# A change to a kernel

A Trainium2 kernel in Tile. Each change is traced through the code before it is run; then its result is given, and at the end why.

## The reference

~~~python
import math
import jax, jax.numpy as jnp
from jax import lax
import numpy as np
D_MODEL = 1024
BATCH = 1
SEQ = 2048
DEPTH = 1
D_MIX = D_MODEL
D_POOL = D_MIX // 2
D_SSM = D_MIX - D_POOL
POOL_WINDOWS = (2, 4, 8, 16)
N_POOL_GROUPS = len(POOL_WINDOWS)
POOL_GROUP = D_POOL // N_POOL_GROUPS
SSM_GROUP = 16
N_SSM_GROUPS = D_SSM // SSM_GROUP
SSM_STATE = 64
D_FF = -(-8 * D_MODEL // (3 * 256)) * 256
RMS_EPS = 1e-6
DT_MIN = 1e-3
DT_MAX = 1e-1
kernel_name = "hybrid_pool_s5_parallel_heads"
def rmsnorm(x, g):
    xf = x.astype(jnp.float32)
    y = xf * lax.rsqrt(jnp.mean(xf * xf, axis=-1, keepdims=True) + RMS_EPS)
    return y.astype(x.dtype) * g
def pool_mixer(u, w_pool, scale):
    b, l, _ = u.shape
    ug = u.astype(jnp.float32).reshape(b, l, N_POOL_GROUPS, POOL_GROUP)
    cs = jnp.cumsum(ug, axis=1)
    n_pos = jnp.arange(1, l + 1, dtype=jnp.float32)
    diffs = []
    for gi, w in enumerate(POOL_WINDOWS):
        c = cs[:, :, gi]
        lagged = jnp.pad(c, ((0, 0), (w, 0), (0, 0)))[:, :l]
        mean = (c - lagged) / jnp.minimum(n_pos, float(w))[None, :, None]
        diffs.append(mean - ug[:, :, gi])
    d = jnp.stack(diffs, axis=2)
    y = jnp.einsum('blgc,gcd->blgd', d, w_pool.astype(jnp.float32)).reshape(b, l, D_POOL)
    return (y * scale.astype(jnp.float32)).astype(u.dtype)
def _complex_affine_combine(e1, e2):
    a1r, a1i, b1r, b1i = e1
    a2r, a2i, b2r, b2i = e2
    ar = a2r * a1r - a2i * a1i
    ai = a2r * a1i + a2i * a1r
    br = a2r * b1r - a2i * b1i + b2r
    bi = a2r * b1i + a2i * b1r + b2i
    return ar, ai, br, bi
def ssm_mixer(u, lam_re, lam_im, log_dt, b_re, b_im, c_re, c_im, d_skip, w_glu, b_glu):
    f32 = jnp.float32
    bsz, l, _ = u.shape
    ug = u.astype(f32).reshape(bsz, l, N_SSM_GROUPS, SSM_GROUP)
    lr, li = lam_re.astype(f32), lam_im.astype(f32)
    dt = jnp.exp(log_dt.astype(f32))[:, None]
    mag = jnp.exp(lr * dt)
    abar_r = mag * jnp.cos(li * dt)
    abar_i = mag * jnp.sin(li * dt)
    den = lr * lr + li * li
    nr, ni = abar_r - 1.0, abar_i
    coef_r = (nr * lr + ni * li) / den
    coef_i = (ni * lr - nr * li) / den
    br, bi = b_re.astype(f32), b_im.astype(f32)
    bbar_r = coef_r[..., None] * br - coef_i[..., None] * bi
    bbar_i = coef_r[..., None] * bi + coef_i[..., None] * br
    bu_r = jnp.einsum('blgh,gph->blgp', ug, bbar_r)
    bu_i = jnp.einsum('blgh,gph->blgp', ug, bbar_i)
    a_r = jnp.broadcast_to(abar_r, (1, l, N_SSM_GROUPS, SSM_STATE))
    a_i = jnp.broadcast_to(abar_i, (1, l, N_SSM_GROUPS, SSM_STATE))
    _, _, s_r, s_i = lax.associative_scan(_complex_affine_combine, (a_r, a_i, bu_r, bu_i), axis=1)
    y = (jnp.einsum('blgp,ghp->blgh', s_r, c_re.astype(f32))
         - jnp.einsum('blgp,ghp->blgh', s_i, c_im.astype(f32))
         + d_skip.astype(f32) * ug).reshape(bsz, l, D_SSM)
    y = jax.nn.gelu(y)
    y = y * jax.nn.sigmoid(y @ w_glu.astype(f32) + b_glu.astype(f32))
    return y.astype(u.dtype)
def swiglu(h, w_gate, w_up, w_down):
    return (jax.nn.silu(h @ w_gate) * (h @ w_up)) @ w_down
def setup_inputs(seed: int = 0) -> dict:
    key = jax.random.key(seed)
    ks = jax.random.split(key, 24)
    f32 = jnp.float32
    nrm = lambda k, s, sc: jax.random.normal(k, s, f32) * sc
    res_scale = (2 * DEPTH) ** -0.5
    n_idx = jnp.arange(SSM_STATE, dtype=f32)
    lam_re = -0.5 + nrm(ks[5], (DEPTH, N_SSM_GROUPS, SSM_STATE), 0.01)
    lam_im = math.pi * n_idx[None, None, :] + nrm(ks[6], (DEPTH, N_SSM_GROUPS, SSM_STATE), 0.01)
    log_dt = jax.random.uniform(ks[7], (DEPTH, N_SSM_GROUPS), f32, math.log(DT_MIN), math.log(DT_MAX))
    return {
        "x": nrm(ks[0], (BATCH, SEQ, D_MODEL), 1.0),
        "norm_mix": 1.0 + nrm(ks[1], (DEPTH, D_MODEL), 0.02),
        "w_in": nrm(ks[2], (DEPTH, D_MODEL, D_MIX), D_MODEL ** -0.5),
        "w_pool": nrm(ks[3], (DEPTH, N_POOL_GROUPS, POOL_GROUP, POOL_GROUP), POOL_GROUP ** -0.5),
        "pool_scale": 1.0 + nrm(ks[4], (DEPTH, D_POOL), 0.02),
        "lam_re": lam_re,
        "lam_im": lam_im,
        "log_dt": log_dt,
        "b_re": nrm(ks[8], (DEPTH, N_SSM_GROUPS, SSM_STATE, SSM_GROUP), (2 * SSM_GROUP) ** -0.5),
        "b_im": nrm(ks[9], (DEPTH, N_SSM_GROUPS, SSM_STATE, SSM_GROUP), (2 * SSM_GROUP) ** -0.5),
        "c_re": nrm(ks[10], (DEPTH, N_SSM_GROUPS, SSM_GROUP, SSM_STATE), (2 * SSM_STATE) ** -0.5),
        "c_im": nrm(ks[11], (DEPTH, N_SSM_GROUPS, SSM_GROUP, SSM_STATE), (2 * SSM_STATE) ** -0.5),
        "d_skip": nrm(ks[12], (DEPTH, N_SSM_GROUPS, SSM_GROUP), 1.0),
        "w_glu": nrm(ks[13], (DEPTH, D_SSM, D_SSM), D_SSM ** -0.5),
        "b_glu": nrm(ks[14], (DEPTH, D_SSM), 0.01),
        "w_out": nrm(ks[15], (DEPTH, D_MIX, D_MODEL), D_MIX ** -0.5 * res_scale),
        "norm_ffn": 1.0 + nrm(ks[16], (DEPTH, D_MODEL), 0.02),
        "w_gate": nrm(ks[17], (DEPTH, D_MODEL, D_FF), D_MODEL ** -0.5),
        "w_up": nrm(ks[18], (DEPTH, D_MODEL, D_FF), D_MODEL ** -0.5),
        "w_down": nrm(ks[19], (DEPTH, D_FF, D_MODEL), D_FF ** -0.5 * res_scale),
        "norm_final": 1.0 + nrm(ks[20], (D_MODEL,), 0.02),
    }
def reference(x, norm_mix, w_in, w_pool, pool_scale, lam_re, lam_im, log_dt, b_re, b_im,
              c_re, c_im, d_skip, w_glu, b_glu, w_out, norm_ffn, w_gate, w_up, w_down,
              norm_final):
    h = x
    for i in range(DEPTH):
        u = rmsnorm(h, norm_mix[i]) @ w_in[i]
        u_pool, u_ssm = u[..., :D_POOL], u[..., D_POOL:]
        y_pool = pool_mixer(u_pool, w_pool[i], pool_scale[i])
        y_ssm = ssm_mixer(u_ssm, lam_re[i], lam_im[i], log_dt[i], b_re[i], b_im[i],
                          c_re[i], c_im[i], d_skip[i], w_glu[i], b_glu[i])
        h = h + jnp.concatenate([y_pool, y_ssm], axis=-1) @ w_out[i]
        h = h + swiglu(rmsnorm(h, norm_ffn[i]), w_gate[i], w_up[i], w_down[i])
    return rmsnorm(h, norm_final)
_drawn_inputs = setup_inputs
def setup_inputs(seed=0):
    import zlib
    import numpy as np
    out = dict(_drawn_inputs(seed))
    spreads = {}
    factors = {'norm_mix': 5.755,
     'pool_scale': 6.846,
     'lam_re': 64.0,
     'lam_im': 43.616,
     'log_dt': 44.56,
     'b_re': 61.28,
     'b_im': 62.256,
     'c_re': 62.248,
     'c_im': 61.488,
     'b_glu': 200.0,
     'norm_ffn': 16.771,
     'norm_final': 25.868}
    for name, (base, spread) in spreads.items():
        noise = np.random.default_rng([zlib.crc32(name.encode()), seed]).standard_normal(out[name].shape)
        drawn = base * np.exp(spread * noise) if base else spread * noise
        out[name] = __import__('jax').numpy.asarray(drawn.astype(out[name].dtype))
    for name, factor in factors.items():
        out[name] = (out[name] * factor).astype(out[name].dtype)
    return out
~~~

## The kernel

This version passes the check below. Parts that the changes do not touch are left out, as marked.

~~~python
import math
import re
from collections import deque
from contextlib import ExitStack
import numpy as np
import concourse.bass as bass
import concourse.tile as tile
from concourse import mybir
from concourse._compat import with_exitstack
from concourse.masks import make_identity
F32 = mybir.dt.float32
F32R = mybir.dt.float32r
I32 = mybir.dt.int32
ALU = mybir.AluOpType
ACTF = mybir.ActivationFunctionType
MUL, ADD, SUB = ALU.mult, ALU.add, ALU.subtract
D = 1024
KD = D // 128
FF = 2816
NF = FF // 128
# ... lines 21 to 34 stand in the diff
PK = {3: 3, 2: 3}
LD, LC, FW, GW, FB = 9, 5, 1.0, 1.0, 3.0
SLOT = re.compile(r"([bstp]\d+)_\d+")
MAGIC = 12582912.0
class Slots:
    def __init__(self, pool, tag, n):
        self.pool, self.free_ids, self.of = pool, deque(f"{tag}{i}" for i in range(n)), {}
        self.count = 0
        self.ready = lambda tag, chunks: 0.0
    def soonest(self):
        return min(((self.ready(t, range(4)), i) for i, t in enumerate(self.free_ids)), default=(1e9, 0))
    def __call__(self, shape, dt=F32):
        if not self.free_ids:
            raise RuntimeError("no free slot")
        i = self.soonest()[1]
        tag = self.free_ids[i]
        del self.free_ids[i]
        self.count += 1
        t = self.pool.tile(shape, dt, tag=tag, name=f"{tag}_{self.count}")
        self.of[id(t)] = (tag, t)
        return t
    def free(self, *ts):
        for t in ts:
            tag, _ = self.of.pop(id(t))
            self.free_ids.append(tag)
    def left(self):
        return len(self.free_ids)
class Units:
    def __init__(self, small, big, quad):
        self.small, self.big, self.quad, self.most, self.used, self.quads = small, big, quad, 0, 0, False
        self.spare, self.of = {F32: [], F32R: []}, {}
    def left(self):
        other = min(len(s) for s in self.spare.values())
        return (self.small.left() + other + 2 * min(self.most - self.used, self.big.left())
                + (4 * self.quad.left() if self.quads else 0))
    def __call__(self, shape, dt=F32):
        spare = self.spare[dt]
        old = min(((p[2].ready(p[2].of[id(p[0])][0], (p[1],)), i) for i, p in enumerate(spare)), default=(1e9, 0))
        pool = self.quad if self.quads and self.quad.left() else self.big if self.used < self.most else None
        new = pool.soonest()[0] + 1.0 if pool else 1e9
        few = self.small.soonest()[0]
        if min(old[0], few, new) == 1e9:
            raise RuntimeError("no free unit")
        if few <= min(old[0], new):
            return self.small(shape, dt)
        if new < old[0]:
            n = 4 if pool is self.quad else 2
            self.used += pool is self.big
# ... lines 83 to 91 left out
    def free(self, *us):
        for u in us:
            if id(u) in self.small.of:
                self.small.free(u)
                continue
            _, part, dt = self.of.pop(id(u))
            t, _, pool, n = part
            rest = [s for s in self.spare[dt] if s[0] is not t]
            if len(self.spare[dt]) - len(rest) == n - 1:
                self.spare[dt] = rest
                pool.free(t)
                self.used -= pool is self.big
            else:
                self.spare[dt].append(part)
class Flow:
    BACK = 4.0
    def __init__(self, nc):
        self.nc, self.now, self.sides = nc, 0.0, []
# ... lines 110 to 120 left out
    def when(self, *aps):
        return max(self.wrote.get(k, 0.0) for ap in aps for k in self._keys(ap))
# ... lines 123 to 151 left out
    def stt(self, e, out, a, s, b, op0, op1):
        self.eng(e).scalar_tensor_tensor(out=out, in0=a, scalar=s, in1=b, op0=op0, op1=op1)
        self._go(e, out, a, s, b)
# ... lines 155 to 157 left out
    def act(self, out, a, func=ACTF.Copy, **kw):
        self.nc.scalar.activation(out=out, in_=a, func=func, **kw)
        self._go("a", out, a)
# ... lines 161 to 170 left out
        self.now = t + us
        self._end(self.now, 0.2, out, ins)
    def dma(self, dst, src):
# ... lines 174 to 182 left out
        for k in self._keys(src):
            self.read[k] = max(self.read.get(k, 0.0), t + DS)
    def read_of(self, ap):
        return max(self.read.get(k, 0.0) for k in self._keys(ap))
    def side(self, gen, kind="v"):
        s = [self.now, gen, kind]
        self.sides.insert(0 if kind is None else len(self.sides), s)
        return s
# ... lines 191 to 198 left out
    def _step(self, s):
# ... lines 200 to 202 left out
        except StopIteration:
            self.sides.remove(s)
    def poll(self):
        for s in list(self.sides):
            n, t0 = 0, self.now
            while s in self.sides and s[0] <= self.now and n < 4 and self.now < t0 + 2.0:
# ... lines 209 to 212 left out
    def drain(self, s):
        n = 0
        while s in self.sides:
# ... lines 216 to 219 left out
    def until(self, cond):
        n = 0
        while not cond():
# ... lines 223 to 230 left out
def hybrid_kernel(ctx: ExitStack, tc: tile.TileContext, x4, win, wpl, wglu, wout, wg, wu, wd, vecs, pinv,
# ... lines 232 to 236 left out
    dpool = ctx.enter_context(tc.tile_pool(name="dram", bufs=1, space=bass.MemoryType.DRAM))
    B, S = Slots(spool, "b", NB_), Slots(spool, "s", NS_)
    T = Units(Slots(spool, "t", NT_), S, B)
    PS = Slots(ppool, "p", 8)
    fl = Flow(nc)
    B.ready = S.ready = T.small.ready = lambda tag, chunks: max(
        [fl.now] + [max(fl.read.get((tag, c), 0.0), fl.wrote.get((tag, c), 0.0)) for c in chunks])
    tt, ts, stt, cp, act, mm = fl.tt, fl.ts, fl.stt, fl.cp, fl.act, fl.mm
# ... lines 245 to 255 left out
    gmix, gffn, gfin = vec[:, 0:8], vec[:, 8:16], vec[:, 16:24]
# ... lines 257 to 259 left out
    hs = [[dpool.tile([128, 2, 512], F32, name=f"hs{t}_{q}") for q in range(4)] for t in range(4)]
    hp = [[dpool.tile([128, 2, 512], F32, name=f"hp{t}_{q}") for q in range(4)] for t in range(4)]
    bs_ = [[dpool.tile([128, 2, 512], F32, name=f"bn{t}_{q}") for q in range(4)] for t in range(4)]
# ... lines 263 to 265 left out
    def load(dst, src):
        fl.dma(dst, src)
    def split(raw, hi, lo, g=None, e="v"):
# ... lines 269 to 271 left out
        else:
            act(hi, raw, scale=g)
            stt(e, lo, raw, g, hi.bitcast(F32), MUL, SUB)
# ... lines 275 to 286 left out
    def rsqrt_cols(parts, idx, c0=0, c1=512, keep=False):
        parts = parts if isinstance(parts, list) else [parts]
        ps = bank()
# ... lines 290 to 303 left out
        for i in range(3):
            tt("v", h, y, y, MUL)
            tt("v", h, h, a, MUL)
            stt("v", rstd[:, idx, js] if i == 2 else y, h, 1.5, y, ADD, MUL)
# ... lines 308 to 315 left out
        ps = bank()
# ... lines 317 to 323 left out
    def x_load(key, tb, q):
        need(1)
        xraw[key, tb, q] = S([128, 2, 512])
        load(xraw[key, tb, q], x4[tb][:, 2 * q:2 * q + 2, :])
# ... lines 328 to 340 left out
    def w_load(m):
        need(1)
        wraw[m] = S([128, 8, 128])
        load(wraw[m], win[m])
    def w_split(m, now=False):
# ... lines 346 to 356 left out
        else:
            fl.side(low(), None)
# ... lines 359 to 364 left out
        ps = yield from rbank(tb)
# ... lines 366 to 369 left out
    def a_unit(key, tb, m, ps, last, after_q=None):
# ... lines 371 to 404 left out
    def pool_unit(gi, half):
# ... lines 406 to 408 left out
        for l in range(gi + 1):
            s = 1 << l
            yield from room(1, 3)
# ... lines 412 to 428 left out
        stt("v", cur, u, -float(w), cur, MUL, ADD)
        S.free(u)
        yield
        yield from room(2, 2)
# ... lines 433 to 438 left out
    def pool_all(half, first):
        while not first():
            yield fl.now + 0.5
        for gi in (3, 2, 1, 0):
            while ("u", gi, half) not in ut:
# ... lines 444 to 449 left out
    def turns(*gs):
        gs = list(gs)
        while gs:
# ... lines 453 to 502 left out
    def ssm_params():
# ... lines 504 to 506 left out
        load(W[:, 0:3, :], prm[:, :, 0:16])
        load(raw[:, 0:2], bep)
# ... lines 509 to 511 left out
        for e in range(2):
            for r in range(2):
                load(cc[64 * e:64 * e + 64, r], cg[64 * e:64 * e + 64, r ^ e, e])
        ds = cpool.tile([16, 32], F32, name="ds")
        load(ds, dsk)
# ... lines 517 to 603 left out
    def room(n, keep):
        while S.left() < n + keep:
            yield fl.now + 0.5
    def banks(n):
        while PS.left() < n + 2:
            yield fl.now + 0.5
    mats, tabs, made, lane_at = {}, {}, set(), [0]
    def ssm_table(s, keep):
        yield from room(1, keep)
# ... lines 613 to 617 left out
        for n in (16, 32, 64, 128):
# ... lines 619 to 622 left out
            for i, k in ((0, b), (1, a)):
                for q in range(2):
                    stt("v", tab[:, i, q, n:2 * n], tab[:, 1 - i, q, 0:n], asn[:, 1, 2 * s + q, k:k + 1],
# ... lines 626 to 628 left out
    def ssm_build(b, e, keep):
        yield from room(3, keep)
# ... lines 631 to 657 left out
        yield from room(2, keep)
# ... lines 659 to 669 left out
        yield from room(2, keep)
# ... lines 671 to 674 left out
        ps = bank(), bank()
# ... lines 676 to 691 left out
        for j in range(8):
            r = 7 - j
            load(T0[r * 16:(r + 1) * 16, :, 16 * j:128], X[:, :, 0:128 - 16 * j])
# ... lines 695 to 698 left out
    def ssm_load_u(b):
        while B.left() < 1 or usn[b] < 4:
# ... lines 701 to 703 left out
        for j in range(8):
            r = 7 - j
            load(U[r * 16:(r + 1) * 16], v[j])
        yield fl.now + (12 if b == 0 else 5)
        Ut[b] = U
    def ssm_in(s):
        b, half = divmod(s, 2)
        while b not in mats or b not in Ut:
# ... lines 712 to 723 left out
    def ssm_out(s, st):
# ... lines 725 to 728 left out
        ps = bank(), bank()
# ... lines 730 to 744 left out
        made.add(s)
# ... lines 746 to 749 left out
    def ssm_lane(keep):
        for s in range(8):
# ... lines 752 to 754 left out
            while s not in tabs or s not in vin:
                yield fl.now + 0.5
            yield from room(3, keep)
# ... lines 758 to 769 left out
            if s < 7:
                fl.side(ssm_in(s + 1), None)
# ... lines 772 to 789 left out
            o = fl.side(ssm_out(s, st), None)
            o[0] = fl.t["v"] + 0.5
    def ssm_store(b):
# ... lines 793 to 795 left out
        for j in range(8):
            load(v[j], U[j * 16:(j + 1) * 16])
        B.free(U)
    def ssm_tables(keep, first):
        for s in range(first, 8, 2):
            while s >= lane_at[0] + TB:
                yield fl.now + 0.5
            yield from ssm_table(s, keep)
    def ssm_prep(e, keep, prep):
        yield from ssm_params()
        for i in range(2):
            prep.append(fl.side(ssm_tables(1, i)))
            fl.sides.insert(0, fl.sides.pop())
        for b in range(4):
            while len(mats) > 1:
# ... lines 811 to 813 left out
        while any(p in fl.sides for p in prep[1:]):
            yield fl.now + 0.5
        S.free(ss["asc"])
    def ssm_io():
        for b in range(4):
            yield from ssm_load_u(b)
            if b:
                while not {2 * b - 2, 2 * b - 1} <= made:
                    yield fl.now + 0.5
                yield from ssm_store(b - 1)
        while not {6, 7} <= made:
# ... lines 825 to 827 left out
    def a1_done(n, tb, mi, ps):
        late.append((tb, mi, ps))
# ... lines 830 to 833 left out
    def a1_flush(n):
        while late and (late[0][0] in Rt or len(late) > n):
# ... lines 836 to 839 left out
    def a1_out(tb, mi, ps):
# ... lines 841 to 843 left out
        fl.side(u_store(tb, mi, st), None)
    def u_store(tb, mi, st):
        yield fl.when(st) - 0.2
        load(us[mi][:, 4 * (tb % 2):4 * (tb % 2) + 4, tb // 2, :], st.rearrange("p (j c) -> p j c", j=4))
# ... lines 848 to 865 left out
    def main():
        hooks = {}
        def at(tb, mi, f, *a):
            hooks.setdefault((tb, mi), []).append(lambda: f(*a))
        T.most = 4
        w_load(4)
        load(vec, vecs)
# ... lines 873 to 876 left out
        load(pin, pinv)
# ... lines 878 to 882 left out
        st_side[ORD[1][0]] = fl.side(stats_x(ORD[1][0]), None)
# ... lines 884 to 887 left out
        for n in range(4):
# ... lines 889 to 891 left out
            if n:
                tb = ORD[1][n]
                hooks.setdefault((n, 0), []).insert(0, lambda tb=tb: st_side.__setitem__(tb, fl.side(stats_x(tb), None)))
        prep, ssm = [], []
        at(0, 1, lambda: prep.append(fl.side(ssm_prep("v", BK, prep))))
        for i in range(4):
            at(3, i, w_load, 3 - i)
        def wpl_load():
            wplt["w"] = T([128, 4, 128])
            load(wplt["w"], wpl)
# ... lines 902 to 914 left out
        at(2, 0, lambda: fl.side(turned(), None))
        at(3, 3, lambda: (ssm.extend([fl.side(ssm_io(), None), fl.side(ssm_lane(LK))]), fl.sides.insert(0, fl.sides.pop())))
# ... lines 917 to 919 left out
        for tb in KEEP:
            for q in range(4):
                xhl[2, tb, q] = xhl.pop((1, tb, q))
        for tb in range(3):
            if tb + 1 in KEEP:
                continue
# ... lines 926 to 929 left out
        def wo_load(half, i):
            t = wr[half, i] = S([128, 2, 4, 128])
            for k in range(2):
                load(t[:, k], wout[2 * i + k][:, 4 * half:4 * half + 4, :])
        def wo_split(half, i):
# ... lines 935 to 938 left out
            else:
                while "t" not in wplt:
# ... lines 941 to 955 left out
        def gl_load(i):
            wr["g", i] = S([128, 2, 4, 128])
            for k in range(2):
                load(wr["g", i][:, k], wglu[2 * i + k])
# ... lines 960 to 966 left out
        def y_load(tb, i):
            t = yr[tb, i] = S([128, 2, 512])
            for k in range(2):
                load(t[:, k].rearrange("p (j c) -> p j c", j=4),
# ... lines 971 to 974 left out
        ht, hin = {}, set()
        def h_load(tb, q):
            ht[tb, q] = S([128, 2, 512])
            load(ht[tb, q], x4[tb][:, 2 * q:2 * q + 2, :])
            if (tb, q) in kept:
                hx[tb, q] = S([128, 2, 512])
                load(hx[tb, q], hp[tb][q])
        def glu(tb):
# ... lines 983 to 988 left out
            for m in range(4):
# ... lines 990 to 1003 left out
                todo.append((m, sg))
# ... lines 1005 to 1013 left out
        def y_ssm(tb, keep=2):
            while ssm[0] in fl.sides:
                yield fl.now + 0.5
            yield from room(2, keep)
            for i in (2, 3):
                y_load(tb, i)
            for i in (2, 3):
                yield fl.when(yr[tb, i]) - 0.2
                yield from room(2, keep)
# ... lines 1023 to 1025 left out
        def h_in(tb, keep=2):
            for q in range(4):
                yield from room(2, keep)
                while (tb, 2 * q) in early and (tb, q) not in kept:
                    yield fl.now + 0.5
                h_load(tb, q)
            for q in range(4):
                if (tb, q) in hx:
                    yield fl.when(ht[tb, q], hx[tb, q]) - 0.2
                    t = hx.pop((tb, q))
                    tt("v", ht[tb, q], ht[tb, q], t, ADD)
                    S.free(t)
                hin.add((tb, q))
        hacc = {}
        def w_part(tb, m, ks, ps):
            for k in ks:
                hi, lo = (t[:, m % 2, k % 4, :] for t in wo[k // 4, m // 2])
                if k < 4:
                    a, b = (t[:, 4 * (tb % 2):4 * (tb % 2) + 4, :].rearrange("p j c -> p (j c)") for t in ph[k, tb // 2])
                else:
                    a, b = (t[:, k % 2, :] for t in yh[tb, k // 2])
                mm(ps, hi, a, k == ks[0], False)
                mm(ps, hi, b, False, False)
                mm(ps, lo, a, False, k == ks[-1])
                if k % 2:
                    yield
        def h_add(tb):
            if (tb, "n") in hacc:
                acc, sq = hacc.pop((tb, "n"))
                tt("v", acc, acc, sq, ADD)
                T.free(sq)
        def h_sq(tb, m):
            sq = T([128, 512])
            act(sq, ht[tb, m // 2][:, m % 2, :], ACTF.Square)
            h_add(tb)
            if m < 2:
                hacc[tb, m] = sq
            elif m == 6:
                tt("v", hacc[tb, 1], hacc[tb, 1], hacc[tb, 0], ADD)
                T.free(hacc.pop((tb, 0)))
                hacc[tb, "n"] = (hacc[tb, 1], sq)
            else:
                hacc[tb, "n"] = (hacc[tb, 1 if m == 7 else m % 2], sq)
        def w_done(tb, m, ps):
            fl.until(lambda: (tb, m // 2) in hin)
            hq = ht[tb, m // 2][:, m % 2, :]
            tt("v", hq, ps, hq, ADD)
            PS.free(ps)
            h_sq(tb, m)
        def h_finish(tb):
# ... lines 1076 to 1099 stand in the diff
            for n, t in enumerate(todo + [None]):
                while n > 4 and not over and (ssm[1] in fl.sides or (1, 3) not in kept):
                    yield fl.now + 0.5
                if t is not None:
                    yield from room(1, 2)
                    gl_load(t[1]) if t[0] == "g" else wo_load(*t)
                if n:
                    t = todo[n - 1]
                    yield fl.now + 1.5
                    yield from room(2, 2)
                    if t[0] == "g":
                        yield from gl_split(t[1])
                    else:
                        yield from wo_split(*t)
        at(WAT[0], WAT[1], lambda: (start.append(fl.side(b_weights(), "w")), fl.sides.insert(1, fl.sides.pop())))
        start = []
        pool_sides.append(fl.side(pool_all(0, lambda: True)))
        fl.sides.insert(0, fl.sides.pop())
        pool_sides.append(fl.side(pool_all(1, lambda: (0, PF) in early or over)))
        fl.sides.insert(1, fl.sides.pop())
        yield from phase_a(2, (3, 2, 1, 0), a2_done, hooks)
        for m in range(4):
            S.free(*whl.pop(m))
        def h_keep(tb, q):
            t = hx.pop((tb, q))
            yield fl.when(t) - 0.2
            load(hp[tb][q], t)
            S.free(t)
            kept.add((tb, q))
        start += [fl.side(y_ssm(0, 0), "w")]
        ysm, hin0 = start[1], []
        go = lambda c: (fl.until(lambda: c() or ysm not in fl.sides), c() and ysm in fl.sides)[1]
        for tb, q in ((tb, q) for tb in range(4) for q in range(4)):
            if (tb, q) == HI:
                hin0.append(fl.side(h_in(0, HK0)))
            if not go(lambda: (tb < 3 or ssm[1] not in fl.sides) and S.left() > 2
                      and all((g, tb // 2) in ph for g in range(4))):
                break
            hx[tb, q] = S([128, 2, 512])
            for m in (2 * q, 2 * q + 1):
                fl.until(lambda: (0, q) in wo)
                ps = bank()
                yield from w_part(tb, m, range(4), ps)
                act(hx[tb, q][:, m % 2, :], ps)
                PS.free(ps)
                early.add((tb, m))
            fl.side(h_keep(tb, q), None)
            if q == 3 and tb % 2:
                for g in range(4):
                    S.free(*ph.pop((g, tb // 2)))
                    if tb == 3:
                        S.free(*wo.pop((0, g)))
        over.append(1)
        hin0 = hin0 or [fl.side(h_in(0, 2))]
# ... lines 1154 to 1159 stand in the diff
        SUMS = ("P5", "P6", "P7", "P4")
        DATA = {"P1": (2, 0), "P3": (3, 2), "P2": (2, 2)}
        bsum = {p: [dpool.tile([128, 2, 512], F32, name=f"bs{p}_{i}") for i in range(2)] for p in SUMS}
        pos = [-1]
        def unit(dt=F32, keep=0):
            while T.left() < 1 + keep:
                yield fl.now + 0.3
            return T([128, 512], dt)
        def place(hh, g, nm):
            return 7 * (NG * hh + g) + ORDER.index(nm)
        def ahead(n, by):
            while pos[0] < n - by:
                yield fl.now + 0.3
        wr_, wraws = {}, {"P1": ((0, 0),), "P5": ((1, 0), (1, 1)), "P3": ((0, 1),)}
        def w_fetch():
            for hh in range(2):
                for g in range(NG):
                    for nm in ORDER:
                        for i, kh in wraws.get(nm, ()):
                            for x, w in (("g", wg), ("u", wu)):
                                yield from ahead(place(hh, g, nm), WL)
                                t = yield from unit(F32, KU)
                                load(t, w[2 * g + i][:, kh * 512:(kh + 1) * 512])
                                wr_[hh, g, x, i, kh] = t
        def w_prep():
            todo = []
            def low(key, t, hi, done):
                yield fl.when(hi) - 0.3
                lo = yield from unit(F32R, KU)
                tt("v", lo, t, hi.bitcast(F32), SUB)
                wop[key] = (hi, lo)
                for d in done:
                    T.free(wr_.pop(d))
            for hh in range(2):
                for g in range(NG):
                    for nm in ORDER:
                        yield from ahead(place(hh, g, nm), WC)
                        for x in "gu":
                            at_w = lambda *k: (hh, g, x) + k
                            for k in wraws.get(nm, ()):
                                while at_w(*k) not in wr_:
                                    yield fl.now + 0.3
                            r = lambda i, kh: wr_[at_w(i, kh)]
                            done = []
                            if nm == "P1":
                                src = (0, 0)
                            elif nm == "P5":
# ... lines 1207 to 1210 left out
                            elif nm == "P6":
                                src = ("s",)
                                tt("v", wr_[at_w("s")], wr_[at_w("s")], r(0, 0), SUB)
                            elif nm == "P3":
# ... lines 1215 to 1217 left out
                            elif nm == "P7":
                                src, done = (1, 0), [(1, 0), (0, 0)]
                                tt("v", r(1, 0), r(0, 0), r(1, 0), SUB)
                            elif nm == "P2":
# ... lines 1222 to 1228 left out
                            todo.append(((hh, x, g, nm), t, hi, [at_w(*d) for d in done]))
# ... lines 1230 to 1235 left out
        def ops_prep(ta, tb_):
            hh = ta // 2
            def get(dt=F32):
                while S.left() < 1 + max(0, T.most - T.used) + res[0]:
                    yield fl.now + 0.3
                return S([128, 2, 512], dt)
            def diff(out, a, b):
                for kp in range(2):
                    yield fl.when(a[kp], b[kp]) - 0.3
                    tt("v", out[kp], a[kp], b[kp], SUB)
            def conv(nm, raw):
                for kp in range(2):
                    hi = yield from get(F32R)
                    yield fl.when(raw[kp]) - 0.3
                    act(hi, raw[kp])
                    lo = yield from get(F32R)
                    yield fl.when(hi) - 0.3
                    tt("v", lo, raw[kp], hi.bitcast(F32), SUB)
                    hop.setdefault((hh, nm), []).append((hi, lo))
            if hh:
                for nm in ORDER:
                    r = []
                    for kp in range(2):
                        t = yield from get()
                        load(t, bsum[nm][kp] if nm in SUMS else bs_[DATA[nm][0]][DATA[nm][1] + kp])
                        r.append(t)
                    yield from conv(nm, r)
                    S.free(*r)
                return
            def have(tb, q0):
                while (tb, q0 + 1) not in bk:
                    yield fl.now + 0.3
                return [bk.pop((tb, q0 + i)) for i in range(2)]
            b11 = yield from have(ta, 0)
            yield from conv("P1", b11)
            b21 = yield from have(ta, 2)
            if P2F:
                yield from conv("P2", b21)
            b12 = yield from have(tb_, 0)
            yield from diff(b11, b12, b11)
            yield from conv("P5", b11)
            b22 = yield from have(tb_, 2)
            yield from diff(b11, b22, b11)
            yield from conv("P6", b11)
            yield from diff(b12, b22, b12)
            yield from conv("P3", b22)
            S.free(*b22)
            yield from conv("P7", b12)
            S.free(*b12)
            if not P2F:
                yield from conv("P2", b21)
            yield from diff(b11, b21, b11)
            S.free(*b21)
            yield from conv("P4", b11)
            S.free(*b11)
        def put(t, to, *free):
            yield fl.when(t) - 0.2
            load(to, t)
# ... lines 1294 to 1303 stand in the diff
            yield from put(r["b11"], to("P5"))
            t2 = yield from unit(F32, KU)
            yield fl.when(r["b22"]) - 0.2
            tt("v", t2, r["b22"], r["b11"], SUB)
            T.free(r["b11"])
            yield from put(t2, to("P6"))
            tt("v", r["b12"], r["b22"], r["b12"], SUB)
            T.free(r["b22"])
            yield from put(r["b12"], to("P7"), r["b12"])
# ... lines 1313 to 1326 stand in the diff
                    for i in range(2):
                        S.free(*gl[i])
                    T.most, res[0] = M0, 0
                elif m == WPM:
                    wp += [fl.side(w_fetch()), fl.side(w_prep())]
                fl.until(lambda: (1, m // 2) in wo)
                ps = bank()
                yield from w_part(tb, m, range(4 if (tb, m) in early else 0, 8), ps)
                w_done(tb, m, ps)
                if tb == 3 and m % 2:
                    for half in range(2):
                        S.free(*wo.pop((half, m // 2), ()))
            for i in (2, 3):
                S.free(*yh.pop((tb, i)))
            if tb % 2 and (0, tb // 2) in ph:
                for g in range(4):
                    S.free(*ph.pop((g, tb // 2)))
            fl.side(h_finish(tb), HK if tb > 1 else "v")
            for n in nxt:
                fl.drain(n)
        gt, fb, kw = {}, {}, iter(range(NG))
        def out_g(f, tb, c, bank_=None):
            sg = T([128, 512])
            act(sg, c, ACTF.Sigmoid)
            yield fl.when(sg) - 0.2
            d = T([128, 512]) if bank_ is not None else c
            tt("v", d, c, sg, MUL)
            T.free(sg)
            if bank_ is not None:
                PS.free(bank_)
            gt[f, tb] = d
        def out_u(f, tb, c, bank_=None):
            yield fl.when(c) - 0.2
            while (f, tb) not in gt:
                yield fl.now + 0.3
            g = gt.pop((f, tb))
            if bank_ is not None:
                tt("v", g, c, g, MUL)
                PS.free(bank_)
                c = g
            else:
                tt("v", c, c, g, MUL)
                T.free(g)
            fb[f % 2, tb % 2] = c
        def keep_ff(hh, g):
            def part(i, j):
                while (i, j) not in fb:
                    yield fl.now + 0.3
                return fb.pop((i, j))
            to = ff[hh][g]
            b12 = yield from part(0, 1)
            b22 = yield from part(1, 1)
            t3 = yield from unit()
            yield fl.when(b12, b22) - 0.2
            tt("v", t3, b22, b12, SUB)
# ... lines 1382 to 1385 left out
            tt("v", b12, b12, b11, SUB)
            yield from put(b11, to["P1"], b11)
            t2 = yield from unit()
            tt("v", t2, b22, b12, SUB)
            yield from put(b12, to["P5"], b12, b22)
# ... lines 1391 to 1397 left out
        def keep_ws(k):
            r = {}
            for i, j in ((0, 0), (1, 0), (1, 1), (0, 1)):
                r[i, j] = yield from unit(F32, KU + 2)
                load(r[i, j], wd[2 * k + j][:, i * 512:(i + 1) * 512])
# ... lines 1403 to 1414 left out
        def matrices(hh, g):
            ta, tb_ = 2 * hh, 2 * hh + 1
# ... lines 1417 to 1419 left out
            def emit(x, f, tb, c, *more):
                fl.side(outs[x](f, tb, c, *more), None)
            for nm in ORDER:
                pos[0] = place(hh, g, nm)
                if hh and g == NG - 1:
                    at_[0] = 2 * (ORDER.index(nm) - 7)
                for x in "gu":
                    fl.until(lambda: (hh, x, g, nm) in wop and len(hop.get((hh, nm), ())) == 2
                             and PS.left() > 0 and T.left() > 3)
                    hi, lo = wop.pop((hh, x, g, nm))
# ... lines 1430 to 1434 left out
                    for k in range(4):
                        bh, bl = (t[:, k % 2, :] for t in hop[hh, nm][k // 2])
# ... lines 1437 to 1443 left out
                    if x == "u" and g == NG - 1:
                        for t in hop.pop((hh, nm)):
# ... lines 1446 to 1449 left out
                    elif nm == "P3":
# ... lines 1451 to 1454 left out
                    elif nm == "P7":
# ... lines 1456 to 1458 left out
                    elif nm == "P2":
# ... lines 1460 to 1465 left out
            fl.side(keep_ff(hh, g), None)
# ... lines 1467 to 1469 left out
        steps = [(hh, p, c) for hh in range(2) for p in ORDER for c in range(NG)]
        where = {k: n for n, k in enumerate(steps)}
        def d_load():
            for n, (hh, p, c) in enumerate(steps):
                while at_[0] < n - LD:
                    yield fl.now + 0.3
                t = yield from unit(F32, KD_)
                if p in DIRECT:
                    i, j = DIRECT[p]
                    load(t, wd[2 * c + j][:, i * 512:(i + 1) * 512])
                else:
                    load(t, ws[c][p])
                raw["a", n] = t
                t = yield from unit(F32, KD_)
                load(t, ff[hh][c][p])
                raw["b", n] = t
        def d_conv():
# ... lines 1487 to 1493 left out
            for n in range(len(steps)):
                while at_[0] < n - LC:
                    yield fl.now + 0.3
                for x in "ab":
                    while (x, n) not in raw:
# ... lines 1499 to 1503 left out
                    todo.append((x, n, t, hi))
# ... lines 1505 to 1507 left out
        def h_get():
            for tb in range(4):
                for q in range(4):
                    while S.left() < 1 or at_[0] < (len(steps) // 2 - 8 if tb > 1 else -100):
                        yield fl.now + 0.3
                    t = S([128, 2, 512])
                    load(t, hs[tb][q])
                    ht[tb, q] = t
        sums, out = {}, {}
        def done_unit(tb, m, c0, c1):
            hq = ht[tb, m // 2][:, m % 2, c0:c1]
# ... lines 1519 to 1525 left out
            if len(l) < 2:
                l.append(sq)
            elif n < 8:
# ... lines 1529 to 1532 left out
            if n == 8:
                while sums[tb, c0, "d"] < 8:
                    yield fl.now + 0.3
                yield from last(tb, c0, c1, sq)
        def down(hh):
            ta, tb_ = 2 * hh, 2 * hh + 1
            USES = {"P1": (ta, 0), "P5": (tb_, 1), "P6": (tb_, 0), "P3": (tb_, 0), "P7": (tb_, 1), "P2": (ta, 0), "P4": (ta, 1)}
            banks_ = {}
            for p in ORDER:
                n0 = where[hh, p, 0]
                tb, i = USES[p]
                ends = hh and tb == ta and p in ("P2", "P4")
# ... lines 1545 to 1549 left out
                def three(m, c, c0, c1):
# ... lines 1551 to 1558 left out
                    mm(ps, al, bh, False, c == NG - 1, us, more=not new)
                def finish(m, c0, c1):
                    fl.until(lambda: all((tb, q) in ht for q in range(4)))
                    fl.until(lambda: T.left() > 1)
                    h = ht[tb, (m + 4 * i) // 2][:, m % 2, c0:c1]
# ... lines 1564 to 1566 left out
                    if ends:
                        fl.side(done_unit(ta, m + 4 * i, c0, c1), None if i else "v")
# ... lines 1569 to 1571 left out
                for c in range(NG - tail):
                    at_[0] = n0 + c
                    for m in range(4):
# ... lines 1575 to 1578 left out
                        if c == NG - 1:
# ... lines 1580 to 1583 left out
                if tail:
                    for c0 in (0, 256):
                        for m in range(4):
                            for c in range(NG - tail, NG):
# ... lines 1588 to 1590 left out
                    for c in range(NG - tail, NG):
                        over(c)
                if p == "P7":
                    fl.side(final(tb_), "l")
                elif p == "P4" and not hh:
                    fl.side(final(ta), "l")
            at_[0] += 1
        def final(tb):
            for m in range(8):
                while T.left() < KD_ + (1 if m else 2):
                    yield fl.now + 0.3
                sq = T([128, 512])
                act(sq, ht[tb, m // 2][:, m % 2, :], ACTF.Square)
# ... lines 1604 to 1610 left out
            while PS.left() < 2:
                yield fl.now + 0.3
            yield from rsqrt_cols(acc, 8 + tb)
            while PS.left() < 2:
# ... lines 1615 to 1617 left out
            act(r, ps)
            PS.free(ps)
            for q in range(4):
                h = ht.pop((tb, q))
                for i in range(2):
                    k = 2 * q + i
                    stt("v", h[:, i, :], h[:, i, :], gfin[:, k:k + 1], r, MUL, MUL)
                    yield fl.now + FW
                yield fl.when(h) - 0.2
                load(out4[tb][:, 2 * q:2 * q + 2, :], h)
                S.free(h)
            T.free(r)
        def last(tb, c0, c1, sq):
            yield from rsqrt_cols(sums[tb] + [sq], 8 + tb, c0, c1, True)
            ps = yield from rbank(8 + tb, c0, c1)
            r = yield from unit()
            act(r[:, c0:c1], ps[:, c0:c1])
            def store(k):
                out.setdefault((tb, c0, k // 2), []).append(k)
                if len(out[tb, c0, k // 2]) == 2:
                    q = k // 2
                    load(out4[tb][:, 2 * q:2 * q + 2, c0:c1], ht[tb, q][:, :, c0:c1])
            def by_pool():
                for k in range(PK[tb]):
                    yield fl.t["g"] - 0.3
                    hk = ht[tb, k // 2][:, k % 2, c0:c1]
                    tt("g", hk, hk, r[:, c0:c1], MUL)
                    store(k)
            side = fl.side(by_pool(), None)
            for k in range(PK[tb], 8):
                yield fl.t["v"] - 0.3
                hk = ht[tb, k // 2][:, k % 2, c0:c1]
                stt("v", hk, hk, gfin[:, k:k + 1], ps[:, c0:c1], MUL, MUL)
                store(k)
            PS.free(ps)
            while side in fl.sides:
                yield fl.now + 0.3
            T.free(r, sq)
        T.quads = True
        T.most = M1
        for hh in range(2):
            for g in range(NG):
                if g == NG - 1 and hh:
                    T.most = MD
                    fl.side(d_load(), None)
                    fl.side(d_conv())
                    fl.side(h_get())
# ... lines 1665 to 1676 stand in the diff
        for s in list(fl.sides):
            fl.drain(s)
    with tc.manual_schedule():
        make_identity(nc, ident)
        nc.vector.memset(ones, 1.0)
        nc.vector.memset(mean, 1.0 / D)
        nc.gpsimd.memset(halo, 0.0)
        fl.run(main())
def _layout(i):
    c = np.ascontiguousarray
    x = i["x"].reshape(2, 128, 2, 4, 8, 128).transpose(0, 2, 5, 4, 3, 1).reshape(4, 128, 8, 512)
    cols = lambda w, k: w.reshape(k, 128, -1, 128).transpose(2, 1, 0, 3)
    vec = lambda v: v.reshape(-1, 128).T
    steps = np.arange(16, dtype=np.float32)
    vecs = np.concatenate([vec(i["norm_mix"][0]), vec(i["norm_ffn"][0]), vec(i["norm_final"]),
                           vec(i["pool_scale"][0]), vec(i["b_glu"][0]),
                           np.broadcast_to(np.concatenate([8.0 * steps, 128.0 * steps]), (128, 32))], 1)
    pos = (np.arange(8)[:, None] + 8 * np.arange(2)[None, :] + 1).astype(np.float32)
    pinv = np.stack([np.float32(2 << g) / np.minimum(pos, np.float32(2 << g)) for g in range(4)]).astype(np.float32)
    pinv = np.broadcast_to(pinv, (128, 4, 8, 2))
    def par(a):
        ep = a.reshape(16, 2, 64).transpose(1, 2, 0).reshape(128, 16)
        return np.concatenate([ep, np.concatenate([a.T, a.T], 0)], 1)
    ldt = np.broadcast_to(i["log_dt"][0][:, None], (32, 64))
    prm = np.stack([par(i["lam_re"][0]), par(i["lam_im"][0]), par(ldt)], 1)
    br, bi, cr, ci = i["b_re"][0], i["b_im"][0], i["c_re"][0], i["c_im"][0]
    ep = lambda a: a.reshape(16, 2, 64, 16).transpose(1, 2, 0, 3).reshape(128, 16, 16)
    bep = np.stack([ep(br), ep(bi)], 1)
    pb = lambda a: a.transpose(1, 0, 2)
    pc = lambda a: a.transpose(2, 0, 1)
    cat = np.concatenate
    bst = np.stack([cat([pb(br), pb(bi)], 0), cat([pb(bi), pb(br)], 0)], 1)
    cst = np.stack([cat([pc(cr), pc(ci)], 0), cat([pc(ci), pc(cr)], 0)], 1)
    arrays = dict(
        x4=x, win=cols(i["w_in"][0], 8), wpl=i["w_pool"][0].transpose(1, 0, 2), wglu=cols(i["w_glu"][0], 4),
        wout=cols(i["w_out"][0], 8), wg=cols(i["w_gate"][0], 8).reshape(NF, 128, 1024),
        wu=cols(i["w_up"][0], 8).reshape(NF, 128, 1024), wd=i["w_down"][0].reshape(NF, 128, 1024),
        vecs=vecs, pinv=pinv, prm=prm, bep=bep, bst=bst, cst=cst, dsk=i["d_skip"][0].T)
    return {n: c(a) for n, a in arrays.items()}
_OUT = (4, 128, 8, 512)
def _unlayout(o):
    return np.ascontiguousarray(
        o.reshape(2, 2, 128, 8, 4, 128).transpose(0, 5, 1, 4, 3, 2).reshape(1, 2048, 1024))
def kernel(**inputs):
    import concourse.bacc as _bacc
    from concourse.bass_utils import run_bass_kernel_spmd as _run
    nc = _bacc.Bacc("TRN2", target_bir_lowering=False, num_devices=1, dynamic_dma_scratch_size=1024)
    arrays, args = {}, []
    for name, a in _layout({n: np.asarray(a) for n, a in inputs.items()}).items():
        arrays[f"in_{name}_dram"] = a
        args.append(nc.dram_tensor(f"in_{name}_dram", a.shape, mybir.dt.from_np(a.dtype), kind="ExternalInput").ap())
# ... lines 1728 to 1732 left out
~~~

## The check

Each version is built for the chip and then run in the instruction-level simulator with its race detector on. The run must end, and the outputs must be finite and agree with the reference within bounds. A version can fail by a data race, a semaphore race, a deadlock, NaN or inf, wrong values, a read of memory that it has not written, or a refusal by the build. The simulator fills memory that was never written with NaN and refuses most reads of bytes that still belong to an earlier tile. Tile gives a tile its slot at its first write; tiles of one tag take their slots in the order in which the code first writes them, while other ready work may be reordered; a deadlock over slots is found when the kernel is built.

## Change 1, to the kernel above

~~~diff
--- before.py
+++ after.py
@@ -21,14 +21,17 @@
 EPS = 1e-6
 NB_, NS_, NT_ = 2, 46, 10
 SL = 0.3
+M2 = 18
+YM = 0
 EA = 2
 WB = 8.0
 KE = 8
 MOST, KU, M0, M1, MD = 18, 8, 8, 12, 30
 WL, WC = 7, 4
-P2F = True
-OP, RS, DS = (1, 4), 2, 3.0
-HI, HK0, WPM, HF = (3, 2), 6, 5, 2
+OK = "l"
+P2F = False
+OP, RS, DS = (2, 0), 4, 3.0
+HI, HK0, WPM, HF = (3,2),6,5,5
 WAT, PF, TB, LK, BK = (3, 1), 3, 2, 1, 2
 HK = "l"
 KD_, KT = 4, 3
@@ -1076,24 +1079,28 @@
             for q in range(4):
                 yield fl.when(ht[tb, q]) - 0.2
                 load(hs[tb][q], ht[tb, q])
+                if tb > 1:
+                    S.free(ht.pop((tb, q)))
             h_add(tb)
             while tb > 1 and pos[0] < HF:
                 yield fl.now + 0.3
             yield from rsqrt_cols(hacc.pop((tb, 1)), 4 + tb)
             ps = yield from rbank(4 + tb)
-            for q in range(4):
-                h = ht.pop((tb, q))
-                for i in range(2):
-                    k = 2 * q + i
-                    stt("v", h[:, i, :], h[:, i, :], gffn[:, k:k + 1], ps, MUL, MUL)
-                    yield
-                if tb < 2:
+            if tb > 1:
+                if not r23:
+                    yield from room(1, 0)
+                    r23.append(S([128, 2, 512]))
+                act(r23[0][:, tb - 2, :], ps)
+            else:
+                for q in range(4):
+                    h = ht.pop((tb, q))
+                    for i in range(2):
+                        k = 2 * q + i
+                        stt("v", h[:, i, :], h[:, i, :], gffn[:, k:k + 1], ps, MUL, MUL)
+                        yield
                     bk[tb, q] = h
-                    continue
-                yield fl.when(h) - 0.2
-                load(bs_[tb][q], h)
-                S.free(h)
             PS.free(ps)
+            fin.add(tb)
         early, hx, kept, over = set(), {}, set(), []
         def b_weights():
             todo = [(0, i) for i in range(4)] + [("g", 0), ("g", 1)] + [(1, i) for i in range(4)]
@@ -1154,6 +1161,7 @@
         for p in prep + ssm + pool_sides + start:
             fl.drain(p)
         T.free(wplt.pop("w"))
+        fin, r23 = set(), []
         hop, wop, wp, res, bk = {}, {}, [], [RS], {}
         NG = NF // 2
         ORDER = PR
@@ -1294,10 +1302,18 @@
             T.free(*free)
         def keep_bs(k):
             kp, i = divmod(k, 2)
+            while not {2, 3} <= fin:
+                yield fl.now + 0.3
             r = {}
             for nm, (tb, q) in (("b11", (2, 0)), ("b12", (3, 0)), ("b22", (3, 2)), ("b21", (2, 2))):
                 r[nm] = yield from unit(F32, KU + 2)
-                load(r[nm], bs_[tb][q + kp][:, i, :])
+                load(r[nm], hs[tb][q + kp][:, i, :])
+                yield fl.when(r[nm]) - 0.2
+                c = 2 * (q + kp) + i
+                stt("v", r[nm], r[nm], gffn[:, c:c + 1], r23[0][:, tb - 2, :], MUL, MUL)
+                if nm != "b12":
+                    yield fl.when(r[nm]) - 0.2
+                    load(bs_[tb][q + kp][:, i, :], r[nm])
             to = lambda nm: bsum[nm][kp][:, i, :]
             yield fl.when(r["b11"], r["b12"]) - 0.2
             tt("v", r["b11"], r["b12"], r["b11"], SUB)
@@ -1313,14 +1329,17 @@
             yield fl.when(r["b21"]) - 0.2
             tt("v", r["b21"], r["b21"], t2, SUB)
             yield from put(r["b21"], to("P4"), r["b21"], t2)
+            if k == 3:
+                S.free(*r23)
         for tb in range(4):
             nxt = []
             for m in range(8):
                 if (tb, m) == OP:
-                    fl.side(ops_prep(0, 1))
+                    fl.side(ops_prep(0, 1), OK)
                 if tb < 3:
-                    if m == 1:
+                    if m == YM:
                         nxt.append(fl.side(y_ssm(tb + 1)))
+                        fl.sides.insert(0, fl.sides.pop())
                     elif m == 4:
                         fl.side(h_in(tb + 1))
                 elif m == 0:
@@ -1665,12 +1684,14 @@
                 elif g == NG - 2 and not hh:
                     T.most = M1
                     fl.side(ops_prep(2, 3)).append(fl.sides.insert(0, fl.sides.pop()))
-                elif not hh and 1 < g < 6:
-                    fl.side(keep_bs(g - 2))
-                elif 0 < g < NG - 1 and (hh or g > 6):
+                elif not hh and 2 < g < 7:
+                    fl.side(keep_bs(g - 3))
+                elif 0 < g < NG - 1 and (hh or g > 7):
                     fl.side(keep_ws(next(kw)))
-                if g == 1:
+                if g == (1 if hh else 2):
                     T.most = MOST
+                elif g == 1:
+                    T.most = M2
                 yield from matrices(hh, g)
         for hh in range(2):
             yield from down(hh)
~~~

### Trace

1. The diff, hunk by hunk.
   - Constants: `M2 = 18`, `YM = 0`, `OK = "l"` are new. `P2F` becomes False, `OP` (2, 0), `RS` 4, `HF` 5.
   - `h_finish`: for tb 2 and 3 it frees the `ht` slots after the `hs` store. It keeps only the broadcast factor, in `r23` (one S slot, [128, 2, 512] F32), and records `fin`. It no longer writes `bs_`.
   - Setup: `fin, r23 = set(), []`.
   - `keep_bs`: waits for `fin`, loads `hs`, scales by `gffn` and `r23`, and stores three of four blocks to `bs_`.
   - End of `keep_bs` and the tb/m loop: `r23` is freed at k == 3. `ops_prep` gets a kind, and `y_ssm` starts at m == 0 in front of the other sides.
   - Product loop: `keep_bs` moves to `2 < g < 7`, `keep_ws` to `g > 7`, and `T.most` is set at g 1 and 2.

2. Names first. `fin` and `r23` are bound in `main` before the tb loop that starts `h_finish`, so the closures find them. `OK`, `M2` and `YM` are module constants. `M2` equals `MOST` at 18, so hh = 0 gets 18 at g = 1 as before, and again at g = 2. For hh = 1, `g == (1 if hh else 2)` gives 18 at g = 1.

3. Early free of `ht`. Does anything read `ht[2, q]` after the pop? `load(hs[tb][q], ht[tb, q])` is issued before `S.free`, and the squares were issued by `w_done` before `h_finish` started. The slot's next tile waits on those accessors. `h_get` later refills `ht` from `hs` for all tb, and `down` waits `all((tb, q) in ht ...)`. This closes.

4. `r23`. Both `h_finish(2)` and `h_finish(3)` pause at `while tb > 1 and pos[0] < HF`, so they can resume close together. Could both pass `if not r23`? If room(1, 0) yields, two entries are possible. Both bodies still write `r23[0]`, slices 0 and 1, and `keep_bs` reads `r23[0]`, so a second entry would only hold a spare slot. `act(r23[0][:, tb - 2, :], ps)` is a ScalarE read of PSUM into SBUF, which is legal. `PS.free(ps)` comes after it. `fin.add(tb)` follows the act, and `while not {2, 3} <= fin` holds the reader until both slices have writers.

5. Arithmetic of the scaled block. The removed code formed h * gffn[k] * ps with k = 2*q + i. The new code uses `c = 2 * (q + kp) + i` on `hs[tb][q + kp][:, i, :]`. For k = 3, kp = 1 and i = 1; b22 has q = 2, so c = 7 and hs[3][3][:, 1, :]. For k = 0, b11 gives c = 0. The factor slice has 512 columns and matches. In-place `stt` on SBUF at one start partition is legal for VectorE.

6. `bs_` readers. `ops_prep(2, 3)` reads `bs_[DATA[nm][0]][DATA[nm][1] + kp]` for P1 (2, 0), P3 (3, 2) and P2 (2, 2). Those are b11, b22 and b21, the three that are stored. b12, at (3, 0), is skipped, and no printed line reads it. Over k = 0..3, both kp and both i are covered. The store of b11 precedes the `tt` that overwrites b11, and Tile orders a write after an earlier read. This closes.

7. Slots in hh = 0. Seven products times two kp times hi and lo is 28 of 46 S slots; `T.most` 18 would make 46, and `r23` adds one. `T.left()` uses `min(self.most - self.used, self.big.left())`, so T simply gets 17. With 10 small units, 34 halves and the quads, `unit(F32, KU + 2)` has a wide pool. No cycle follows from the printed lines. `P2F` False only delays the P2 conversion; b21 is still intact there, since `diff(b11, b21, b11)` writes b11, not b21.

8. The product loop by hand, with NF = 2816 // 128 = 22 and NG = 11. `kw` is `iter(range(NG))`, which hands out 0..10. In the code before the change, for hh = 0, g = 2..5 ran `keep_bs`, g = 6 ran nothing, g = 7 and 8 ran `keep_ws`, and g = 9 went to the `ops_prep(2, 3)` branch. For hh = 1, g = 1..9 ran `keep_ws`. That is 2 + 9 = 11 calls, exactly NG.

9. After the change, for hh = 0, g = 3, 4, 5, 6 run `keep_bs(0..3)`. g = 7 satisfies neither `2 < g < 7` nor `g > 7`. g = 8 runs `keep_ws(0)`, g = 9 goes to `ops_prep`, and g = 10 fails `g < NG - 1`. For hh = 1, g = 1..9 run `keep_ws(1)` to `keep_ws(9)`, and g = 10 goes to the `d_load` branch. That is 1 + 9 = 10 calls. `next(kw)` never yields 10.

10. Who needs index 10? `steps` covers c in range(NG), so c = 10 occurs for every p in both halves. `d_load` takes `load(t, wd[...])` only for `p in DIRECT`; otherwise it runs `load(t, ws[c][p])`. `keep_ws(k)` is the printed generator that forms combinations from `wd[2 * k + j]`. With k = 10 never run, W-side sums for c = 10 have no writer. Could `keep_ff` fill them? It writes `ff[hh][g]`, a different set. The allocation of `ws` and the tail of `keep_ws` are left out; the printed call site is the only use of `kw`, and no other caller is printed.

11. What does that read meet? While `down(0)` runs, `d_load` issues, for c = 10 of the first non-direct product, a DMA from a DRAM tile with no writer. No dependency can supply those bytes, and nothing makes the load wait for a missing producer. The read is of unwritten memory on every schedule; NaN in the output would only be its consequence.

12. Weighing. The riskiest new access on the FFN operand side, the `r23[0]` read, is closed by the `fin` wait. Moving `y_ssm` and `ops_prep` turns on slot timing, whose polling is left out, and gives no shown cycle. The certain fault is the lost eleventh `keep_ws`. The forecast is a read of never-written memory at `ws[10][p]`. A build error is possible only if the left-out code creates `ws[k]` lazily.

Verdict before the run: it reads memory that it has not written, or goes out of bounds (chance of passing: 4 in 100).

### Result

The version produced NaN or inf.

~~~text
NonfiniteError: ws10_P5_325 has 65536 nan elements, 100%
~~~

## Trying a fix

Steps 9 to 11 found it: `ws10_P5_325` is `ws[10]["P5"]`, and its 65536 NaN elements are one whole 128 by 512 block. The edit to `g > 7` set it off. A repair must supply the eleventh `keep_ws`; g = 7 of hh = 0 is idle.

~~~diff
--- before.py
+++ after.py
@@ -1687,5 +1687,5 @@
                 elif not hh and 2 < g < 7:
                     fl.side(keep_bs(g - 3))
-                elif 0 < g < NG - 1 and (hh or g > 7):
+                elif 0 < g < NG - 1 and (hh or g > 6):
                     fl.side(keep_ws(next(kw)))
                 if g == (1 if hh else 2):
~~~

With `g > 6`, hh = 0 runs `keep_ws` at g = 7 and 8 and hh = 1 at g = 1 to 9: eleven calls, indices 0 to 10. `keep_bs` still owns g = 3 to 6. The new risk is that `keep_ws(0)` competes for units with a late `keep_bs(3)`, or delays it past `ops_prep(2, 3)` at g = 9. Its reserve of `KU + 2` and the restored original g make that unlikely. Chance of passing: 86 in 100.

The patched version passed the check.

The run confirms that the one-line patch cures the fault under this check; the patched version was not run on a chip. It adds no ordering between instructions: it gives `ws[10]` its writer again and leaves the rest of the change in place. It gives up only the pause at g = 7 of hh = 0. The forecast's worry, `keep_ws(0)` beside a late `keep_bs(3)`, did not fail the run, which does not show how much room was left.

## Why change 1 failed

A DRAM tile that is loaded needs a producer, and no dependency can stand in for one that the code never starts. That `ws[10]` has none follows from the code; the NaN fill is the simulator's. Before the change, the branches on g, with g = 9 of hh = 0 taken by `ops_prep(2, 3)`, called `next(kw)` once per index. A chip would be harmed too: `down` would multiply whatever the DRAM held. This is not run on a chip.

The trace in hindsight. The cause was foreseen. The message reports NaN in the DRAM tile, where the trace expected the read itself to be reported and spoke of NaN only in the output, as "its consequence". Steps 8 and 9 decided it, and recounted they hold.

Step 10 rested on the left-out tail of `keep_ws` and the left-out allocation of `ws`. The message shows that the tile exists and holds only NaN, which also ends step 12's doubt about a lazily created `ws[k]`. The patched version keeps the `r23`, `fin`, `bs_` and slot-timing changes of steps 3 to 7, so those doubts close for the check.

To carry over. When a change shifts the loop indices at which jobs are started from a shared iterator such as `next(kw)`, recount the calls over every pass of the loops, branch by branch, against every index that the later loads use.
